# Reordering the end of the attention phase on the tensor, scalar and vector engines, ahead of the MLP

A Trainium2 kernel in raw Bass, reviewed for correctness before it was run.

## The reference

~~~python
import jax, jax.numpy as jnp
from jax import lax
import numpy as np
D_MODEL = 1024
BATCH = 1
SEQ = 512
DEPTH = 2
HEAD_DIM = 64
N_GROUPS = 4
GROUP_WIDTH = D_MODEL // N_GROUPS
D_MIX = N_GROUPS * GROUP_WIDTH
A_Q_HEADS = GROUP_WIDTH // HEAD_DIM
A_KV_HEADS = 2
D_Q_HEADS = GROUP_WIDTH // HEAD_DIM
D_KV_HEADS = 2
B_HEADS = GROUP_WIDTH // HEAD_DIM
C_HEADS = GROUP_WIDTH // HEAD_DIM
CONV_WIDTH = 3
WINDOW = 128
BLOCK = 128
GRID_W = 64
AXIS_DIM = HEAD_DIM // 2
ROPE_THETA = 10000.0
D_FF = 4 * D_MODEL
LN_EPS = 1e-5
RMS_EPS = 1e-6
DN_ALPHA = (2 * DEPTH) ** 0.25
DN_BETA = (8 * DEPTH) ** -0.25
NEG_INF = -1e30
SPLIT_SIZES = (
    A_Q_HEADS * HEAD_DIM, A_KV_HEADS * HEAD_DIM, A_KV_HEADS * HEAD_DIM,
    GROUP_WIDTH, GROUP_WIDTH, GROUP_WIDTH,
    GROUP_WIDTH,
    D_Q_HEADS * HEAD_DIM, D_KV_HEADS * HEAD_DIM, D_KV_HEADS * HEAD_DIM,
)
D_IN_PROJ = 2048
kernel_name = 'hymba_style_hybrid_encoder'
def layer_norm(x, g, b):
    xf = x.astype(jnp.float32)
    mu = jnp.mean(xf, axis=-1, keepdims=True)
    var = jnp.mean(jnp.square(xf - mu), axis=-1, keepdims=True)
    return ((xf - mu) * lax.rsqrt(var + LN_EPS) * g + b).astype(x.dtype)
def rms_norm(x, g):
    xf = x.astype(jnp.float32)
    return (xf * lax.rsqrt(jnp.mean(jnp.square(xf), axis=-1, keepdims=True) + RMS_EPS) * g).astype(x.dtype)
def split_columns(h):
    parts, start = [], 0
    for size in SPLIT_SIZES:
        parts.append(h[..., start:start + size])
        start += size
    return parts
def split_heads(t, n_heads):
    return t.reshape(t.shape[0], t.shape[1], n_heads, HEAD_DIM)
def windowed_gqa_sink(q, k, v, sink):
    b_, s_, hq, hd = q.shape
    hkv = k.shape[2]
    g_ = hq // hkv
    nblk = s_ // BLOCK
    qb = q.reshape(b_, nblk, BLOCK, hkv, g_, hd)
    def windows(t):
        tp = jnp.pad(t, ((0, 0), (BLOCK, BLOCK), (0, 0), (0, 0))).reshape(b_, nblk + 2, BLOCK, hkv, hd)
        return jnp.concatenate([tp[:, :-2], tp[:, 1:-1], tp[:, 2:]], axis=2)
    kw, vw = windows(k), windows(v)
    scores = jnp.einsum('bnqkgd,bnskd->bnkgqs', qb, kw, preferred_element_type=jnp.float32) * (hd ** -0.5)
    q_pos = jnp.arange(s_).reshape(nblk, BLOCK)
    k_pos = (jnp.arange(nblk)[:, None] - 1) * BLOCK + jnp.arange(3 * BLOCK)[None, :]
    dist = jnp.abs(q_pos[:, :, None] - k_pos[:, None, :])
    valid = (dist <= WINDOW) & ((k_pos >= 0) & (k_pos < s_))[:, None, :]
    slopes = jnp.exp2(-8.0 * jnp.arange(1, hq + 1, dtype=jnp.float32) / hq).reshape(hkv, g_)
    bias = -slopes[None, :, :, None, None] * dist.astype(jnp.float32)[:, None, None, :, :]
    scores = jnp.where(valid[:, None, None], scores + bias, NEG_INF)
    sink_col = jnp.broadcast_to(sink.astype(jnp.float32).reshape(hkv, g_, 1, 1), scores.shape[:-1] + (1,))
    probs = jax.nn.softmax(jnp.concatenate([scores, sink_col], axis=-1), axis=-1)[..., :-1]
    out = jnp.einsum('bnkgqs,bnskd->bnqkgd', probs.astype(v.dtype), vw)
    return out.reshape(b_, s_, hq * hd)
def short_conv_mixer(u, gate_b, gate_c, conv_w):
    z = gate_c * u
    y = lax.conv_general_dilated(
        z, conv_w[:, None, :], window_strides=(1,),
        padding=((CONV_WIDTH // 2, CONV_WIDTH // 2),),
        dimension_numbers=('NWC', 'WIO', 'NWC'),
        feature_group_count=z.shape[-1])
    return gate_b * y
def fourier_mixer(u):
    b_, s_, c_ = u.shape
    ug = u.astype(jnp.float32).reshape(b_, s_, C_HEADS, c_ // C_HEADS)
    y = jnp.fft.fft2(ug, axes=(1, 3), norm='ortho').real
    return y.reshape(b_, s_, c_).astype(u.dtype)
def rotate_half_axis(seg, ang):
    m = ang.shape[-1]
    c = jnp.cos(ang)[None, :, None, :]
    s = jnp.sin(ang)[None, :, None, :]
    x1, x2 = seg[..., :m], seg[..., m:]
    return jnp.concatenate([x1 * c - x2 * s, x2 * c + x1 * s], axis=-1)
def axial_rope(t, ang_row, ang_col):
    tf = t.astype(jnp.float32)
    out = jnp.concatenate([rotate_half_axis(tf[..., :AXIS_DIM], ang_row),
                           rotate_half_axis(tf[..., AXIS_DIM:], ang_col)], axis=-1)
    return out.astype(t.dtype)
def dense_gqa_blocks(q, k, v):
    b_, s_, hq, hd = q.shape
    hkv = k.shape[2]
    g_ = hq // hkv
    nblk = s_ // BLOCK
    qb = q.reshape(b_, nblk, BLOCK, hkv, g_, hd).transpose(1, 0, 2, 3, 4, 5)
    def one_block(q_blk):
        sc = jnp.einsum('bqkgd,bskd->bkgqs', q_blk, k, preferred_element_type=jnp.float32) * (hd ** -0.5)
        p = jax.nn.softmax(sc, axis=-1)
        return jnp.einsum('bkgqs,bskd->bqkgd', p.astype(v.dtype), v)
    out = lax.map(one_block, qb)
    return out.transpose(1, 0, 2, 3, 4, 5).reshape(b_, s_, hq * hd)
def setup_inputs(seed: int = 0) -> dict:
    key = jax.random.key(seed)
    ks = jax.random.split(key, 16)
    f32 = jnp.float32
    nrm = lambda k, shape: jax.random.normal(k, shape, dtype=f32)
    return {
        'x': nrm(ks[0], (BATCH, SEQ, D_MODEL)),
        'ln_in_g': 1.0 + 0.02 * nrm(ks[1], (D_MODEL,)),
        'ln_in_b': 0.02 * nrm(ks[2], (D_MODEL,)),
        'w_in': nrm(ks[3], (DEPTH, D_MODEL, D_IN_PROJ)) * D_MODEL ** -0.5,
        'conv_w': nrm(ks[4], (DEPTH, CONV_WIDTH, GROUP_WIDTH)) * CONV_WIDTH ** -0.5,
        'sink': 0.5 * nrm(ks[5], (DEPTH, A_Q_HEADS)),
        'qn_g': 1.0 + 0.02 * nrm(ks[6], (DEPTH, HEAD_DIM)),
        'kn_g': 1.0 + 0.02 * nrm(ks[7], (DEPTH, HEAD_DIM)),
        'grp_g': 1.0 + 0.02 * nrm(ks[8], (DEPTH, D_MIX)),
        'w_out': nrm(ks[9], (DEPTH, D_MIX, D_MODEL)) * (D_MIX ** -0.5) * DN_BETA,
        'ln1_g': 1.0 + 0.02 * nrm(ks[10], (DEPTH, D_MODEL)),
        'ln1_b': 0.02 * nrm(ks[11], (DEPTH, D_MODEL)),
        'w1': nrm(ks[12], (DEPTH, D_MODEL, D_FF)) * (D_MODEL ** -0.5) * DN_BETA,
        'w2': nrm(ks[13], (DEPTH, D_FF, D_MODEL)) * (D_FF ** -0.5) * DN_BETA,
        'ln2_g': 1.0 + 0.02 * nrm(ks[14], (DEPTH, D_MODEL)),
        'ln2_b': 0.02 * nrm(ks[15], (DEPTH, D_MODEL)),
    }
def reference(x, ln_in_g, ln_in_b, w_in, conv_w, sink, qn_g, kn_g, grp_g, w_out,
              ln1_g, ln1_b, w1, w2, ln2_g, ln2_b):
    f32 = jnp.float32
    b_, s_, _ = x.shape
    rows = s_ // GRID_W
    row_idx = jnp.repeat(jnp.arange(rows), GRID_W)
    col_idx = jnp.tile(jnp.arange(GRID_W), rows)
    inv_freq = ROPE_THETA ** (-jnp.arange(0, AXIS_DIM, 2, dtype=f32) / AXIS_DIM)
    ang_row = row_idx.astype(f32)[:, None] * inv_freq[None, :]
    ang_col = col_idx.astype(f32)[:, None] * inv_freq[None, :]
    h = layer_norm(x, ln_in_g, ln_in_b)
    for l in range(DEPTH):
        proj = h @ w_in[l]
        a_q, a_k, a_v, b_u, b_b, b_c, c_u, d_q, d_k, d_v = split_columns(proj)
        out_a = windowed_gqa_sink(split_heads(a_q, A_Q_HEADS), split_heads(a_k, A_KV_HEADS),
                                  split_heads(a_v, A_KV_HEADS), sink[l])
        out_b = short_conv_mixer(b_u, b_b, b_c, conv_w[l])
        out_c = fourier_mixer(c_u)
        qd = axial_rope(rms_norm(split_heads(d_q, D_Q_HEADS), qn_g[l]), ang_row, ang_col)
        kd = axial_rope(rms_norm(split_heads(d_k, D_KV_HEADS), kn_g[l]), ang_row, ang_col)
        out_d = dense_gqa_blocks(qd, kd, split_heads(d_v, D_KV_HEADS))
        g = grp_g[l]
        mix = jnp.concatenate(
            [rms_norm(o, g[i * GROUP_WIDTH:(i + 1) * GROUP_WIDTH])
             for i, o in enumerate((out_a, out_b, out_c, out_d))], axis=-1)
        h = layer_norm(DN_ALPHA * h + mix @ w_out[l], ln1_g[l], ln1_b[l])
        ffn = jnp.square(jax.nn.relu(h @ w1[l])) @ w2[l]
        h = layer_norm(DN_ALPHA * h + ffn, ln2_g[l], ln2_b[l])
    return h
_drawn_inputs = setup_inputs
def setup_inputs(seed=0):
    import zlib
    import numpy as np
    out = dict(_drawn_inputs(seed))
    spreads = {}
    factors = {'sink': 8.0, 'qn_g': 8.0, 'kn_g': 8.0, 'grp_g': 5.751}
    for name, (base, spread) in spreads.items():
        noise = np.random.default_rng([zlib.crc32(name.encode()), seed]).standard_normal(out[name].shape)
        drawn = base * np.exp(spread * noise) if base else spread * noise
        out[name] = __import__('jax').numpy.asarray(drawn.astype(out[name].dtype))
    for name, factor in factors.items():
        out[name] = (out[name] * factor).astype(out[name].dtype)
    return out
~~~

## The kernel before

This version passed the check below.

Parts that the change does not touch are left out, as marked.

~~~python
import math
from contextlib import ExitStack
import numpy as np
import concourse.bass as bass
from concourse import mybir
F32 = mybir.dt.float32
F32R = mybir.dt.float32r
ALU = mybir.AluOpType
ACT = mybir.ActivationFunctionType
AX_X = mybir.AxisListType.X
P = 128
D_MODEL = 1024
SEQ = 512
DEPTH = 2
HEAD_DIM = 64
GROUP = 256
D_FF = 4 * D_MODEL
WINDOW = 128
GRID_W = 64
AXIS_DIM = HEAD_DIM // 2
ROPE_THETA = 10000.0
LN_EPS = 1e-5
RMS_EPS = 1e-6
ALPHA = (2 * DEPTH) ** 0.25
A_HEADS = 4
TOK = SEQ // P
KT = D_MODEL // P
BANK = 512
BLOCK = 2048
RAW = 2
RING = 4
PARTS = 4
PART = BLOCK // PARTS
IN_BLOCKS = 2 * D_MODEL // (BLOCK // KT)
OUT_BLOCKS = 4
CHUNKS = D_FF // D_MODEL
CHUNK_BLOCKS = 8
MLP0 = IN_BLOCKS + OUT_BLOCKS
BLOCKS = MLP0 + CHUNKS * CHUNK_BLOCKS
MLP_G0 = 48
HALF_TOK = SEQ // 2
HALF_KT = KT // 2
CHUNK_G = 22
CHUNK_OPERANDS = 11
W0, W1, W2, W3, B11, T1, T2, B22, T3, B21, T4 = range(CHUNK_OPERANDS)
SLOT = (0, 1, 2, 3, 0, 1, 2, 3, 1, 0, 2)
RELEASED = {W2: 0, W3: 0, B11: 2, T1: 4, T2: 6, B22: 8, T3: 12, B21: 10, T4: 14}
NEXT_RELEASED = (18, 20)
A11, A12, A22, S1, S2, S3, S4 = range(7)
CHUNK_ADDS = 14
LANDED = (MLP0 // RAW + 2 * CHUNKS, MLP0 // RAW + 3 * CHUNKS)
QK = GROUP + P
QK_HEADS = QK // HEAD_DIM
UNITS = 32
HALF = SEQ // 2 + 1
COL_CONV, COL_GRP, COL_HEADS, COL_SINK = 0, 6, 10, 14
N_COLS = 18
PER_LAYER = dict(
# ... lines 59 to 80 left out
STAGES = 4
PAIRS = UNITS // 2
EARLY = 3
# ... lines 84 to 95 left out
SIDE_STEPS = {-1: [("s", 0)]}
# ... lines 97 to 101 left out
SIDE = sum((SIDE_STEPS[_step] for _step in sorted(SIDE_STEPS)), [])
FIRST_OF = {}
# ... lines 104 to 113 left out
def build(nc, x_in, w_in, cols_in, rows_in, qk_gain_in, rope_in, dist_in, dft_in, head_dft_in, ident_first_in, out):
    ctx = ExitStack()
    with ctx:
        sems = {}
        def sem(name):
            sems[name] = ctx.enter_context(nc.semaphore(name))
# ... lines 120 to 210 left out
        bank = [ctx.enter_context(nc.psum_tensor(f"bank{i}", [P, BANK], F32)) for i in range(8)]
# ... lines 212 to 330 left out
        def _(pe):
            pe.wait_ge(ident_landed, 16)
            pe.wait_ge(const_set, 2)
            def three(dst, s_hi, s_lo, m_hi, m_lo, first, last):
                pe.matmul(dst, s_hi, m_hi, start=first, stop=False)
                pe.matmul(dst, s_hi, m_lo, start=False, stop=False)
                return pe.matmul(dst, s_lo, m_hi, start=False, stop=last)
            def turn_half(l, which, t, half):
                wait(pe, l, "normed", 2 * TOK * which + 2 * t + half + 1)
                for c in range(4):
# ... lines 341 to 343 left out
            def turn(l, t):
                if t >= 1:
                    wait(pe, l, "h_lo", 2 * (t - 1) + 2)
                turn_half(l, 0, t, 0)
                turn_half(l, 0, t, 1)
            def w_cols(b, kt, width, c0, n):
                o = kt * width + c0
# ... lines 351 to 375 left out
            for l in range(DEPTH):
# ... lines 377 to 500 left out
                for kv in range(2):
                    turn_keys(bank[6 + kv], dk_twice, kv)
                def side(k):
                    item = SIDE[k]
                    b = bank[6 + k % 2]
# ... lines 506 to 531 left out
                            last = three(b[:], mix_hi[:, c, t * P:(t + 1) * P], mix_lo[:, c, t * P:(t + 1) * P],
                                         *w_cols(IN_BLOCKS + g, j, D_MODEL, n * BANK, BANK), j == 0, j == 1)
                        last.then_inc(sems["products"], 1)
                def turn_stream(t):
                    name, n = {1: ("prob_copied", UNITS), 2: ("mix_lo", 10), 3: ("added", 32)}[t]
                    wait(pe, l, name, n)
                    turn_half(l, 1, t, 0)
                    turn_half(l, 1, t, 1)
                for ct in range(2):
                    wait(pe, l, "freq_copied", ct + 1)
                    done = 0
                    for which, n, at in ((0, HALF // 2 + 1, 0), (1, HALF // 2 - 1, HALF + 1), (0, HALF // 2, 1), (1, HALF // 2, HALF)):
                        last = pe.matmul(bank[4 + ct][:, at:at + 2 * n - 1:2], head_dft[:, which, :],
                                         freq[:, ct, done:done + n], start=True, stop=True)
                        done += n
                    last.then_inc(sems["mixed"], 1)
                side(0)
                def turn_inverse(q):
                    wait(pe, l, "inv_widened", q + 1)
                    for j in range(2):
                        last = pe.transpose(bank[4 + q % 2][:, GROUP + j * P:GROUP + (j + 1) * P], inv_wide[:, j * P:(j + 1) * P], ident)
                    last.then_inc(sems["inv_turned"], 1)
                def sum_quad(q):
                    wait(pe, l, "out_square_added", q + 1)
                    pe.matmul(bank[4 + q % 2][:, GROUP:GROUP + 1], head_square[:, 0:P], ones[:], start=True, stop=True)\
                      .then_inc(sems["quad_sum"], 1)
                def turn_probs(u):
                    _, _, _, _, k0, k1 = unit(u)
                    wait(pe, l, "probs", u + 1)
                    if u >= 2:
                        wait(pe, l, "prob_copied", u - 1)
                    for i in range(k1 - k0):
                        last = pe.transpose(bank[2 + u % 2][:, i * P:(i + 1) * P], stage[:, u % STAGES, i * P:(i + 1) * P], ident)
                    last.then_inc(sems["prob_turned"], 1)
                def take_values(p):
                    in_d, j, _, _, k0, k1 = unit(2 * p)
                    wait(pe, l, "prob_copied", 2 * p + 2)
                    if p == 0:
                        wait(pe, l, "fourier_out", 2)
                    if p % 2 == 0 and p >= 4:
                        wait(pe, l, "square_mean", 2 + p // 2 - 1)
                    for i in range(k1 - k0):
                        for kv in range(2):
                            d = slice(kv * HEAD_DIM, (kv + 1) * HEAD_DIM)
                            v = dv[:, k0 + i, d] if in_d else tk[:, k0 + i, 2 * P + kv * HEAD_DIM:2 * P + (kv + 1) * HEAD_DIM]
                            done = pe.matmul(bank[4 + (p // 2) % 2][d, j * P:(j + 1) * P], v, pT[p % 2][:, kv, i * P:(i + 1) * P],
                                             start=(i == 0), stop=(i == k1 - k0 - 1))
                            if i == k1 - k0 - 1:
                                done.then_inc(sems["attended"], 1)
                for p in range(PAIRS):
                    for u in pair(p):
                        if u >= 2:
                            scores(u)
                    for k in sides_of(p):
                        side(k)
                    if p >= 3 and p % 2:
                        take_values(p - 3)
                        take_values(p - 2)
                    if quad_scaled_in(p) is not None:
                        turn_inverse(quad_scaled_in(p))
                    for u in pair(p - 1):
                        turn_probs(u)
                    if quad_high_in(p) is not None:
                        sum_quad(quad_high_in(p))
                wait(pe, l, "probs", UNITS)
                turn_half(l, 1, 0, 0)
                take_values(PAIRS - 2)
                for u in pair(PAIRS - 1):
                    turn_probs(u)
                sum_quad(6)
                turn_half(l, 1, 0, 1)
                take_values(PAIRS - 1)
                turn_inverse(7)
                last_sides = list(sides_of(PAIRS))
                side(last_sides[0])
                side(last_sides[1])
                sum_quad(7)
                turn_stream(1)
                side(last_sides[2])
                side(last_sides[3])
                def hidden(m, kt, t0, t1, first, last):
                    s_hi, s_lo = w_cols(m // 2, kt, 2 * P, (m % 2) * P, P)
                    c = slice(t0 * P, t1 * P)
                    return three(bank[m][:, c], s_hi, s_lo, h_hi[:, kt, c], h_lo[:, kt, c], first, last)
                def operand_ready(c, i):
                    pe.wait_ge(sems["w_lo"], operand(l, c, i + 1))
                def hidden_tile(c, m):
                    if m % 2 == 0:
                        operand_ready(c, m // 2)
                    for kt in range(KT):
                        last = hidden(m, kt, 0, TOK, kt == 0, kt == KT - 1)
                    last.then_inc(sems["products"], 1)
                def half_product(a, b, dst, t, kt, first):
                    q = slice(t * P, (t + 1) * P)
                    s_hi, s_lo = hid_hi[:, kt, a, q], hid_lo[:, kt, a, q]
                    m_hi, m_lo = w_cols(SLOT[b], kt, BANK, 0, BANK)
                    start, stop, goes_on = first and kt == 0, kt == HALF_KT - 1, not first
                    pe.matmul(bank[dst + t][:], s_hi, m_hi, start=start, stop=False, skip_group_check=goes_on)
                    pe.matmul(bank[dst + t][:], s_hi, m_lo, start=False, stop=False, skip_group_check=goes_on)
                    done = pe.matmul(bank[dst + t][:], s_lo, m_hi, start=False, stop=stop, skip_group_check=goes_on)
                    if kt == HALF_KT - 1:
                        done.then_inc(sems["products"], 1)
                def halves(c, last_chunk):
                    def added(n):
                        pe.wait_ge(sems["added"], l * PER_LAYER["added"] + c * CHUNK_ADDS + (32 + n))
                    def hidden_ready(n):
                        pe.wait_ge(sems["hidden_lo"], l * 12 * CHUNKS + c * 12 + n)
                    operand_ready(c, B11)
                    for t in range(2):
                        pe.wait_ge(sems["relu"], l * 32 + c * KT + (6 + t + 1))
                        for kt in range(HALF_KT):
                            if t == 0:
                                hidden_ready(3 * kt + 1)
                            half_product(A11, B11, 6, t, kt, True)
                    operand_ready(c, T1)
                    for kt in range(HALF_KT):
                        hidden_ready(3 * kt + 3)
                        for t in range(2):
                            half_product(S1, T1, 4, t, kt, True)
                    for a, b, dst, first, n in ((S2, T2, 6, False, 1), (S4, B22, 4, False, 3), (A12, B21, 2, True, None),
                                                (S3, T3, 6, False, 5), (A22, T4, 6, False, 11)):
                        operand_ready(c, b)
                        for t in range(2):
                            if n is not None:
                                added(n + t)
                            for kt in range(HALF_KT):
                                if last_chunk and l < DEPTH - 1 and b == T4 and (t, kt) == (0, 3):
                                    turn(l + 1, 0)
                                half_product(a, b, dst, t, kt, first)
                def hidden_early(m):
                    if m % 2 == 0:
                        operand_ready(0, m // 2)
                    for kt in range(KT):
                        if m == EARLY - 1 and kt == 2:
                            turn_stream(3)
                        hidden(m, kt, 0, 2, kt == 0, kt == KT - 1)
                wait(pe, l, "h_lo", 8 + 4)
                hidden_early(0)
                hidden_early(1)
                turn_stream(2)
                hidden_early(2)
                wait(pe, l, "h_lo", 8 + 8)
                for m in range(EARLY):
                    for kt in range(KT):
                        last = hidden(m, kt, 2, 4, kt == 0, kt == KT - 1)
                    last.then_inc(sems["products"], 1)
# ... lines 678 to 691 left out
        def _(act):
# ... lines 693 to 702 left out
            def split_gained_half(l, b, j, released):
# ... lines 704 to 706 left out
                act.activation(w_hi[:, b % RING, c], w_raw[:, b % RAW, c], ACT.Copy, scale=cols[:, g:g + 1])\
                   .then_inc(sems["w_hi" if j else "gained_hi"], 1)
            def stream_high(l, which, t, half):
                wait(act, l, "turned", 8 * which + 2 * t + half + 1)
                src, dst = turned_half(which, t, half)
# ... lines 712 to 734 left out
            split_part(0, 0, 1)
            stream_high(0, 0, 0, 0)
            stream_high(0, 0, 0, 1)
            act.wait_ge(w_landed[0], 16)
            split_part(0, 0, 2)
# ... lines 740 to 749 left out
            with act.Fori(0, DEPTH) as l:
                for t in range(1, TOK):
                    stream_high(l, 0, t, 0)
                    stream_high(l, 0, t, 1)
                split(l, 2)
                split(l, 3)
# ... lines 756 to 826 left out
                    wait(act, l, "mixed", ct + 1)
                    act.copy(sine[:, ct, :], bank[4 + ct][:, HALF:SEQ]).then_inc(sems["sine_copied"], 1)
                def copy_inverse(q):
                    wait(act, l, "inv_turned", q + 1)
                    if q >= 1:
                        wait(act, l, "head_out", q)
                    act.copy(inv_rows[:], bank[4 + q % 2][:, GROUP:]).then_inc(sems["inv_copied"], 1)
                def square_head_out(q):
                    wait(act, l, "head_out", q + 1)
                    if q >= 1:
                        wait(act, l, "quad_sum", q)
                    act.activation(head_square[:], head_out[:, q % 2, :], ACT.Square).then_inc(sems["out_square"], 1)
                def mix_high_quad(q):
                    src, dst = quad_out(q)
                    act.copy(mix_hi[dst], src).then_inc(sems["mix_hi"], 1)
                def split_half(b, half, released):
                    if half == 0:
                        act.wait_ge(w_landed[b % RAW], l * (16 * LANDED[b % RAW]) + 16 * (b // RAW + 1))
                        wait(act, l, "products", released)
                    c = slice(half * BLOCK // 2, (half + 1) * BLOCK // 2)
                    done = act.copy(w_hi[:, b % RING, c], w_raw[:, b % RAW, c])
                    if half == 1:
                        done.then_inc(sems["w_hi"], 1)
                def copy_turned(u):
                    _, _, _, _, k0, k1 = unit(u)
                    wait(act, l, "prob_turned", u + 1)
                    if u >= 4:
                        wait(act, l, "attended", u - 3)
                    act.copy(pT[(u // 2) % 2][:, u % 2, 0:(k1 - k0) * P], bank[2 + u % 2][:, 0:(k1 - k0) * P]).then_inc(sems["prob_copied"], 1)
                def stream_high_tile(t):
                    stream_high(l, 1, t, 0)
                    stream_high(l, 1, t, 1)
                for p in range(PAIRS):
                    if quad_high_in(p) is not None:
                        square_head_out(quad_high_in(p))
                    for u in pair(p):
                        if u >= 2:
                            exponents(u)
                    if p in (0, 1):
                        wait(act, l, "fourier_out", p + 1)
                        wait(act, l, "square_sum", 1)
                        square(p, co[:, p, :])
                        act.copy(mix_hi[:, 2 + p, :], co[:, p, :]).then_inc(sems["mix_hi"], 1)
                    if quad_high_in(p) is not None:
                        mix_high_quad(quad_high_in(p))
                    if quad_scaled_in(p) is not None:
                        copy_inverse(quad_scaled_in(p))
                    for u in pair(p - 1):
                        copy_turned(u)
                    if p in (2, 4):
                        j = p // 2 - 1
                        wait(act, l, "mix_lo", 2)
                        wait(act, l, "dq_copied", j + 1)
                        act.copy(dq_even[:, j, :], dq[:, j, :]).then_inc(sems["dq_hi"], 1)
                        act.copy(dq_odd[:, j, :], dq[:, j, :]).then_inc(sems["dq_hi"], 1)
                    if p in (3, 5):
                        split_gained_half(l, 11, (p - 3) // 2, 16)
                    if p in (6, 7):
                        split_half(12, p - 6, 24)
                    if p in (9, 10):
                        split_half(13, p - 9, 32)
                square_head_out(6)
                mix_high_quad(6)
                for u in pair(PAIRS - 1):
                    copy_turned(u)
                copy_inverse(7)
                stream_high_tile(0)
                def row_moments(i, t, n_added):
                    junk = y[:].rearrange("p a n -> p (a n)")
                    if i:
                        wait(act, l, "row_square", i)
                    wait(act, l, "added", n_added)
                    act.activation(junk, x[:, t, :], ACT.Copy, accum_out=row_sum[:, i:i + 1]).then_inc(sems["row_sum"], 1)
                    wait(act, l, "row_sum", i + 1)
                    act.activation(neg_mean[:, i:i + 1], row_sum[:, i:i + 1], ACT.Copy, scale=-1.0 / D_MODEL).then_inc(sems["neg_mean"], 1)
                    wait(act, l, "neg_mean", i + 1)
                    act.activation(junk, x[:, t, :], ACT.Square, bias=neg_mean[:, i:i + 1], accum_out=row_square[:, i:i + 1])\
                       .then_inc(sems["row_square"], 1)
                wait(act, l, "head_out", 8)
                mix_high_quad(7)
                square_head_out(7)
                stream_high_tile(1)
                row_moments(0, 2, 30)
                row_moments(1, 3, 32)
                stream_high_tile(2)
                stream_high_tile(3)
                def chunk(c, last):
                    def squared(m):
                        act.wait_ge(sems["products"], l * PER_LAYER["products"] + c * CHUNK_G + (MLP_G0 + m + 1))
                        if m >= 2:
                            act.wait_ge(sems["hidden_hi"], l * (12 * CHUNKS) + c * 12 + 3 * (m // 2 - 1) + 2)
                            if m % 2 == 0:
                                act.wait_ge(sems["hidden_sum"], l * (16 * CHUNKS) + c * 16 + 4 * (m // 2))
                            else:
                                act.wait_ge(sems["hidden_lo"], l * (12 * CHUNKS) + c * 12 + 3 * (m // 2 - 1) + 2)
                        act.activation(y[:, m % 2, :], bank[m][:], ACT.Relu, scale=ALPHA ** -0.5).then_inc(sems["relu"], 1)
                        act.wait_ge(sems["relu"], l * 32 + c * KT + (m + 1))
                        act.activation(y[:, m % 2, :], y[:, m % 2, :], ACT.Square).then_inc(sems["hidden_square"], 1)
                        act.wait_ge(sems["hidden_square"], l * 32 + c * KT + (m + 1))
                    def first_quarter(i):
                        act.copy(hid_hi[:, i, A11, :], y[:, 0, 0:HALF_TOK]).then_inc(sems["hidden_hi"], 1)
                    def other_quarters(i):
                        act.copy(hid_hi[:, i, A12:A22 + 1, :], y[:, 1, :].rearrange("p (a n) -> p a n", a=2)).then_inc(sems["hidden_hi"], 1)
                    def sums(i):
                        act.wait_ge(sems["hidden_sum"], l * (16 * CHUNKS) + c * 16 + 4 * (i + 1))
                        act.copy(hid_hi[:, i, S1:S4 + 1, :], hid_sum[:]).then_inc(sems["hidden_hi"], 1)
                    split_in_chunk(l, c, W2)
                    for i in range(HALF_KT):
                        squared(2 * i)
                        first_quarter(i)
                        if i >= 2:
                            split_in_chunk(l, c, (T1, T2)[i - 2])
                        squared(2 * i + 1)
                        other_quarters(i)
                        if i == 0:
                            split_in_chunk(l, c, W3)
                        sums(i)
                        if i == 0:
                            split_in_chunk(l, c, B11)
                    for i in (B22, T3, B21, T4):
                        split_in_chunk(l, c, i)
                    if not last:
                        for i in range(2):
                            split_of_next_chunk(l, c, i)
                with act.Fori(0, CHUNKS - 1) as c:
                    chunk(c, False)
                chunk(CHUNKS - 1, True)
                def split_parts(b, raw):
                    wait(act, l + 1, "products", NEXT_RELEASED[b] - CHUNK_G)
                    for part in range(PARTS):
                        split_part(l + 1, b, part, raw)
                def spread_rows(which):
                    for half in range(2):
                        c = slice(which * D_MODEL + half * BANK, which * D_MODEL + (half + 1) * BANK)
                        act.copy(bank[2 * which + half][:], rows[:, c]).then_inc(rows_spread, 1)
                with act.If(l > DEPTH - 2):
                    act.wait_ge(sems["rows"], 16 * 2 * DEPTH)
                    spread_rows(0)
                def second_moments(t):
                    if t == 0:
                        wait(act, l, "hidden_lo", 12 * CHUNKS)
                    row_moments(2 + t, t, 32 + CHUNK_ADDS * (CHUNKS - 1) + (8, 9, 12)[t] + 1)
                second_moments(0)
                with act.If(l < DEPTH - 1):
                    act.wait_ge(third_landed, (l + 1) * (48 * CHUNKS))
                    split_parts(0, w_third[:])
                second_moments(1)
                with act.If(l < DEPTH - 1):
                    act.wait_ge(w_landed[1], (l + 1) * (16 * LANDED[1]) + 16)
                    split_parts(1, w_raw[:, 1, :])
                    stream_high(l + 1, 0, 0, 0)
                    stream_high(l + 1, 0, 0, 1)
                    second_moments(2)
                with act.If(l > DEPTH - 2):
# ... lines 981 to 989 left out
        def _(dve):
# ... lines 991 to 1075 left out
            def normalise_first(l, t):
                centre(2 * l + 1, t, first_of_layer(l, t))
                scale(2 * l + 1, t)
            def low_half(l, which, t, half):
                wait(dve, l, "h_hi", 8 * which + 2 * t + half + 1)
                src, dst = turned_half(which, t, half)
                dve.tensor_tensor(h_lo[dst], src, h_hi[dst].bitcast(F32), ALU.subtract).then_inc(sems["h_lo"], 1)
            def stream_low(l, which, t):
                low_half(l, which, t, 0)
                low_half(l, which, t, 1)
            def input_stats(t):
                dve.wait_ge(x_landed[t], 16)
# ... lines 1088 to 1113 left out
            row_stats(1, 0)
            low_half(0, 0, 0, 0)
            row_stats(1, 1)
            variance(1, 4, 2, LN_EPS)
            low_half(0, 0, 0, 1)
            first_norm(1)
            input_stats(2)
            stream_low(0, 0, 1)
            first_norm(2)
            input_stats(3)
            stream_low(0, 0, 2)
            first_norm(3)
            with dve.Fori(0, DEPTH) as l:
                dve.wait_ge(sems["param"], l * 32 + 32)
                stream_low(l, 0, 3)
                split(l, 2)
                split(l, 3)
# ... lines 1131 to 1216 left out
                def invert_quad(q):
# ... lines 1218 to 1221 left out
                    dve.reciprocal(inv[:, b, :], p_sum[:, b, :]).then_inc(sems["inv_denom"], 1)
                def scale_quad(q):
                    b = q % 2
                    wait(dve, l, "attended", 4 * q + 4)
# ... lines 1226 to 1258 left out
                        dve.tensor_reduce(neg_mx[:, sl], bank[u % 2][:, 0:n], AX_X, ALU.max, negate=True).then_inc(sems["neg_max"], 1)
                row_maximum(0)
                row_maximum(1)
                mix_low(0, 0, bo[:, 0, :])
                mix_low(0, 1, bo[:, 1, :])
                def side(k):
                    item = SIDE[k]
                    b = bank[6 + k % 2]
                    if item[0] == "s":
                        g = item[1]
                        wait(dve, l, "square_sum", g + 1)
                        mean_square(mean_sq[:, g, :], b[:, 0:TOK], g)
                    elif item[0] == "w":
                        _, g, t, n = item
                        wait(dve, l, "products", 16 + adds_before(k) + 1)
                        if n == 0:
                            wait(dve, l, "group_rstd", g + 1 if g < 2 else 2 + 4 * (g - 2) + t + 1)
                        if last_add(k):
                            wait(dve, l, "added", last_add(k))
                        xs = x[:, t, n * BANK:(n + 1) * BANK]
                        dve.scalar_tensor_tensor(out=xs, in0=b[:], scalar=group_r[:, g, t:t + 1], in1=xs, op0=ALU.mult, op1=ALU.add)\
                           .then_inc(sems["added"], 1)
                        if g == 3:
                            if t < 2:
                                wait(dve, l, "added", adds_before(k) + 1)
                                row_stats(t, n)
                                if n == 1:
                                    variance(t, l * 6 + (8 + 2 * t + 2), first_of_layer(l, t))
                for kv in range(2):
                    wait(dve, l, "k_hi", 2 + kv + 1)
                    dve.tensor_tensor(dk_lo[:, kv, :], bank[6 + kv][:], dk_hi[:, kv, :].bitcast(F32), ALU.subtract)\
                       .then_inc(sems["k_lo"], 1)
                side(0)
                for ct in range(2):
                    wait(dve, l, "sine_copied", ct + 1)
                    cosine, o = bank[4 + ct], co[:, ct, :]
                    dve.tensor_tensor(o[:, 1:HALF - 1], cosine[:, 1:HALF - 1], sine[:, ct, :], ALU.subtract).then_inc(sems["fourier_step"], 1)
                    dve.tensor_tensor(o[:, SEQ - 1:HALF - 1:-1], cosine[:, 1:HALF - 1], sine[:, ct, :], ALU.add).then_inc(sems["fourier_step"], 1)
                    dve.tensor_copy(o[:, 0:HALF:HALF - 1], cosine[:, 0:HALF:HALF - 1]).then_inc(sems["fourier_out"], 1)
                for p in range(PAIRS):
                    if quad_mean_in(p) is not None:
                        mean_quad(quad_mean_in(p))
                    for u in pair(p):
                        if u >= 2:
                            row_maximum(u)
                        if u % 2 == 0:
                            for k in sides_of(p):
                                if SIDE[k][0] == "s":
                                    side(k)
                    for k in sides_of(p):
                        if SIDE[k][0] == "w":
                            side(k)
                    if quad_high_in(p) is not None:
                        mix_low_quad(quad_high_in(p))
                    if quad_inverted_in(p) is not None:
                        invert_quad(quad_inverted_in(p))
                    if quad_scaled_in(p) is not None:
                        scale_quad(quad_scaled_in(p))
                    if p in (4, 6):
                        split_gained_half(l, 11, (p - 4) // 2)
                    if p == 14:
                        normalise_first(l, 0)
                invert_quad(7)
                mix_low_quad(6)
                normalise_first(l, 1)
                mean_quad(6)
                scale_quad(7)
                stream_low(l, 1, 0)
                last_sides = list(sides_of(PAIRS))
                side(last_sides[0])
                mix_low_quad(7)
                side(last_sides[1])
                mean_quad(7)
                stream_low(l, 1, 1)
                side(last_sides[2])
                side(last_sides[3])
                k = 2 * l + 1
                variance_of_squares(l, 0, 2)
                centre(k, 2, None, False, 0)
                scale(k, 2)
                variance_of_squares(l, 1, 3)
                centre(k, 3, None, False, 1)
                scale(k, 3)
                wait(dve, l, "w_lo", 14)
                stream_low(l, 1, 2)
                stream_low(l, 1, 3)
                def chunk(c, last):
                    quarter = {A11: y[:, 0, 0:HALF_TOK], A12: y[:, 1, 0:HALF_TOK], A22: y[:, 1, HALF_TOK:SEQ]}
                    a21 = y[:, 0, HALF_TOK:SEQ]
                    def hidden_high(n):
                        dve.wait_ge(sems["hidden_hi"], l * (12 * CHUNKS) + c * 12 + n)
                    def first_quarter(i):
                        hidden_high(3 * i + 1)
                        dve.tensor_tensor(hid_lo[:, i, A11, :], quarter[A11], hid_hi[:, i, A11, :].bitcast(F32), ALU.subtract)\
                           .then_inc(sems["hidden_lo"], 1)
                    def other_quarters(i):
                        def sum_(dst, a, b, op, after):
                            if after is not None:
                                dve.wait_ge(sems["hidden_sum"], l * (16 * CHUNKS) + c * 16 + 4 * i + after)
                            dve.tensor_tensor(hid_sum[:, dst - S1, :], a, b, op).then_inc(sems["hidden_sum"], 1)
                        so_far = {k: hid_sum[:, k - S1, :] for k in (S1, S2)}
                        if i:
                            dve.wait_ge(sems["hidden_lo"], l * (12 * CHUNKS) + c * 12 + 3 * i)
                        dve.wait_ge(sems["hidden_square"], l * 32 + c * KT + 2 * i + 2)
                        sum_(S1, a21, quarter[A22], ALU.add, None)
                        sum_(S3, quarter[A11], a21, ALU.subtract, None)
                        sum_(S2, so_far[S1], quarter[A11], ALU.subtract, 1)
                        sum_(S4, quarter[A12], so_far[S2], ALU.subtract, 3)
                        hidden_high(3 * i + 2)
                        dve.tensor_tensor(hid_lo[:, i, A12:A22 + 1, :], y[:, 1, :].rearrange("p (a n) -> p a n", a=2),
                                          hid_hi[:, i, A12:A22 + 1, :].bitcast(F32), ALU.subtract).then_inc(sems["hidden_lo"], 1)
                        hidden_high(3 * i + 3)
                        dve.tensor_tensor(hid_lo[:, i, S1:S4 + 1, :], hid_sum[:], hid_hi[:, i, S1:S4 + 1, :].bitcast(F32),
                                          ALU.subtract).then_inc(sems["hidden_lo"], 1)
                    def add(n):
                        p, t = n // 2, n % 2
                        ready, dst, half, tile, before = ((1, 6, 0, 0, None), (3, 4, 1, 2, None), (5, 6, 1, 0, None), (7, 4, 1, 0, 4),
                                                          (9, 2, 0, 0, 0), (11, 6, 1, 2, 2), (13, 6, 0, 2, None))[p]
                        dve.wait_ge(sems["products"], l * PER_LAYER["products"] + c * CHUNK_G + (MLP_G0 + 8 + ready + t))
                        dve.wait_ge(sems["added"], l * PER_LAYER["added"] + c * CHUNK_ADDS + (32 if before is None else 32 + before + t + 1))
                        xs = x[:, tile + t, half * BANK:(half + 1) * BANK]
                        dve.tensor_tensor(xs, bank[dst + t][:], xs, ALU.add).then_inc(sems["added"], 1)
                    def stats_of(tile, half, after):
                        wait(dve, l, "added", 32 + CHUNK_ADDS * (CHUNKS - 1) + after + 1)
                        row_stats(tile, half)
                    def variance_of_stats(t, n_stats, n_moments):
                        variance(t, l * 6 + (12 + n_stats), l * 3 + (6 + n_moments))
                    def low(*operands):
                        for i in operands:
                            split_in_chunk(l, c, i)
                    low(W2)
                    first_quarter(0)
                    other_quarters(0)
                    low(W3)
                    first_quarter(1)
                    low(B11)
                    other_quarters(1)
                    sum_weights(l, c, T1)
                    first_quarter(2)
                    low(T1)
# ... lines 1399 to 1428 left out
                    with dve.If(l < DEPTH - 1):
# ... lines 1430 to 1436 left out
                        scale(k, 1)
                        stream_low(l + 1, 0, 0)
                        add(12)
                        stats_of(3, 1, 11)
# ... lines 1441 to 1443 left out
                        centre(k, 2, None, False, 4)
                        stream_low(l + 1, 0, 1)
                        for part in range(PARTS):
                            split_part(l + 1, 1, part)
# ... lines 1448 to 1451 left out
                        centre(k, 3, l * 3 + (6 + 1))
                        stream_low(l + 1, 0, 2)
                        scale(k, 3)
                    with dve.If(l > DEPTH - 2):
# ... lines 1456 to 1585 left out
def lay_out(x, ln_in_g, ln_in_b, w_in, conv_w, sink, qn_g, kn_g, grp_g, w_out, ln1_g, ln1_b, w1, w2, ln2_g, ln2_b):
# ... lines 1587 to 1629 left out
    qk_gain = np.stack([np.concatenate([np.tile(a["qn_g"][l], 4), np.tile(a["kn_g"][l], 2)])
# ... lines 1631 to 1655 left out
def kernel(**inputs):
# ... lines 1657 to 1660 left out
    for name, array in lay_out(**inputs).items():
        arrays[f"in_{name}"] = np.ascontiguousarray(array)
        args.append(nc.dram_tensor(f"in_{name}", array.shape, mybir.dt.from_np(array.dtype), kind="ExternalInput").ap())
    out = nc.dram_tensor("out_h", (TOK, P, D_MODEL), F32, kind="ExternalOutput").ap()
# ... lines 1665 to 1668 left out
~~~

## The change

The change shortens the end of each layer's attention phase by giving each engine ready work while the last head quad goes through its chain. The tensor engine turns the last probabilities and runs tile 2's two output-projection products before it takes the last values and sums quad 6. Quad 7's square sum moves behind the first product of tile 3. The scalar and vector engines split their work on tile 0's transposed halves to match, so half 0 goes before quad 7's scaling and half 1 after it.

~~~diff
--- before.py
+++ after.py
@@ -594,21 +594,21 @@
                     if quad_high_in(p) is not None:
                         sum_quad(quad_high_in(p))
                 wait(pe, l, "probs", UNITS)
                 turn_half(l, 1, 0, 0)
-                take_values(PAIRS - 2)
                 for u in pair(PAIRS - 1):
                     turn_probs(u)
-                sum_quad(6)
-                turn_half(l, 1, 0, 1)
-                take_values(PAIRS - 1)
-                turn_inverse(7)
                 last_sides = list(sides_of(PAIRS))
                 side(last_sides[0])
                 side(last_sides[1])
-                sum_quad(7)
+                sum_quad(6)
+                take_values(PAIRS - 2)
+                take_values(PAIRS - 1)
+                turn_inverse(7)
+                turn_half(l, 1, 0, 1)
                 turn_stream(1)
                 side(last_sides[2])
+                sum_quad(7)
                 side(last_sides[3])
                 def hidden(m, kt, t0, t1, first, last):
                     s_hi, s_lo = w_cols(m // 2, kt, 2 * P, (m % 2) * P, P)
                     c = slice(t0 * P, t1 * P)
@@ -889,9 +889,9 @@
                 mix_high_quad(6)
                 for u in pair(PAIRS - 1):
                     copy_turned(u)
                 copy_inverse(7)
-                stream_high_tile(0)
+                stream_high(l, 1, 0, 0)
                 def row_moments(i, t, n_added):
                     junk = y[:].rearrange("p a n -> p (a n)")
                     if i:
                         wait(act, l, "row_square", i)
@@ -904,8 +904,9 @@
                        .then_inc(sems["row_square"], 1)
                 wait(act, l, "head_out", 8)
                 mix_high_quad(7)
                 square_head_out(7)
+                stream_high(l, 1, 0, 1)
                 stream_high_tile(1)
                 row_moments(0, 2, 30)
                 row_moments(1, 3, 32)
                 stream_high_tile(2)
@@ -1321,16 +1322,17 @@
                 invert_quad(7)
                 mix_low_quad(6)
                 normalise_first(l, 1)
                 mean_quad(6)
-                scale_quad(7)
-                stream_low(l, 1, 0)
+                low_half(l, 1, 0, 0)
                 last_sides = list(sides_of(PAIRS))
                 side(last_sides[0])
+                side(last_sides[1])
+                scale_quad(7)
                 mix_low_quad(7)
-                side(last_sides[1])
+                low_half(l, 1, 0, 1)
+                stream_low(l, 1, 1)
                 mean_quad(7)
-                stream_low(l, 1, 1)
                 side(last_sides[2])
                 side(last_sides[3])
                 k = 2 * l + 1
                 variance_of_squares(l, 0, 2)
~~~

## The check

The check is the build for the chip, then a run in the instruction-level simulator with its race detector on. The run must end, and the outputs must be finite and agree with the reference within bounds. The ways it can end:

A. it passes
B. a data race: two accesses to the same memory (SBUF, PSUM or DRAM) that nothing orders, a PSUM bank conflict among them
C. a semaphore race: a wait that different increments can meet, or an increment or clear that is not ordered with a wait and can change what the wait sees
D. deadlock or hang: instructions wait on each other for ever, whether the build finds the cycle, the simulator stops, or the run times out
E. NaN or inf turns up in an output or on the way
F. wrong values: finite, but they differ from the reference by more than the check allows
G. a read of memory that was never written or still holds another tile's data, or an access out of bounds
H. the build refuses the kernel: no space, an operand or instruction that the hardware rules do not allow, or a check of the builder such as low-precision accumulation
I. the chip stops the program with an error

## The review, before the run

The change only moves calls. Arithmetic, shapes and the set of increments are unchanged. The risks are a wait cycle, or a hazard that the old order covered silently.

**Counts.** Each semaphore fed by a moved call keeps its order:
- `turned`, `h_hi` and `h_lo` still go (0,0), (0,1), tile 1.
- `products` and `added` still follow the four last sides in order.
- `quad_sum` is still 6 then 7, and `attended` is still pair 14 then 15.

No threshold changes meaning.

**Wait cycle, traced through the tail.**
- PE: `turn_half(l, 1, 0, 0)` needs `probs` 32 and the tile 0 norm made at p == 14.
- `turn_probs(30)` and `(31)` need `prob_copied` 29 and 30. ACT gives those in its p = 15 trip.
- Sides 0 and 1 are tile 2 of group 3. They need quad 6's mix, and banks 6/7 freed by adds from inside the loop.
- DVE issues `mix_low_quad(6)` before it can block in `mean_quad(6)`, so sides 0 and 1 can run and `sum_quad(6)` follows.
- `take_values(15)` needs `prob_copied` 32. ACT's `copy_turned(30)` and `(31)` wait for `attended` 27 and 28. Pair 13 gives those inside the loop, so they do not need pair 14.
- `turn_inverse(7)` releases `copy_inverse(7)`, then `stream_high(l, 1, 0, 0)`, then DVE's `low_half(l, 1, 0, 0)`. Nothing on PE before `turn_inverse(7)` needs DVE past `mean_quad(6)`.
- DVE then runs sides 0 and 1 and `scale_quad(7)` (`attended` 32). That gives `head_out` 8, which ACT awaits before `mix_high_quad(7)`.
- `square_head_out(7)` needs `quad_sum` 7, already given.
- `stream_high(l, 1, 0, 1)` and tile 1 need PE transposes that wait only on norms and `prob_copied`.
- DVE's `mean_quad(7)` needs `sum_quad(7)`, now behind PE's side 2. That side needs `mix_low_quad(7)` and the add of side 0, both earlier on DVE. No cycle.

**Banks 2/3.** `turn_probs` waits for the copies of units 28 and 29. `turn_stream(1)` waits for `prob_copied` 32. Safe.

**pT.** Pair 15 overwrites pair 13's buffer behind `attended` 27/28. Pair 14 uses the other buffer, so delaying `take_values(14)` past those copies is harmless.

**Bank 4.** `sum_quad(6)` writes column 256. The attended values and inverse there were read to make `head_out` 7, which precedes `out_square_added` 7. Safe.

**Bank 5.** Pairs 14 and 15 are quad 7. `take_values(14)` waits for `square_mean` 8, which is `mean_quad(5)`'s read. `turn_inverse(7)` is still behind it. `sum_quad(7)` waits on squares of `head_out` 8, after `copy_inverse(7)` and `scale_quad(7)` have read the bank. The accumulation groups there have closed.

**Lost implication.** `h_lo` 12 used to follow `mean_quad(7)` on DVE and no longer does. `hidden_early(0)` and `(1)` write banks 0 and 1, and need only the low halves. The next writer of banks 4/5 appears to be `turn_stream(2)`: besides `mix_lo` 10, its `turn_half` waits for tile 2's `normed`. DVE's `scale(k, 2)` is after `mean_quad(7)` and side 3, so that read stays covered.

**Banks 0/1.** `probs` 32 is waited before half 0, so half 1 may come later freely. The MLP overwrite waits for `h_lo` 12.

**head_square.** `square_head_out(7)` still waits for `quad_sum` 7.

**head_out on DVE.** `mix_low_quad(7)` now directly follows `scale_quad(7)`. Its high part comes from ACT after `head_out` 8, which should order the same-engine read.

**group_r.** Side 2 directly follows `mean_quad(7)`, but waits for `group_rstd` 10.

**x.** Tile 2's adds come earlier; the reader `row_moments(0, 2, 30)` waits for `added` 30.

**Numerics and build rules.** No operand, dtype or accumulation order changes.

Least trust: the unshown preambles of PE's `side`, and whichever engine makes `out_square_added` and `inv_widened`. PE now reaches sides 0 and 1 earlier, so their mix waits must be explicit. The same generic code serves the loop's sides, which supports that. In every placement tried for the two unshown producers the order has no cycle.

Chances: A 0.91, B 0.03, C 0.01, D 0.03, E 0.003, F 0.01, G 0.003, H 0.003, I 0.001.

Forecast: A

## The result

The version passed the check. It also gave the right result on a Trainium2 chip.

## An earlier try

An earlier version of this change failed with a data race:

~~~text
PsumBankConflict: PSUM bank conflict (core 0): Activation READ(bank5) and the earlier PE WRITE(bank5) both use PSUM bank 5, partitions 0-31, and nothing orders them: the earlier instruction is PE instruction #955 and engine Activation is only synchronized with PE instructions through #944. Two engines may not access one 2048-byte PSUM bank within the same 32-partition quadrant at the same time, reads included and whether or not their bytes overlap (here partitions 0-63 on PE and 0-127 on Activation): the bank is one single-ported RAM per partition and the hardware does not arbitrate. On trn2 the NEFF runs to completion and NRT reports TRAINIUM_NC_ERROR_TYPE_PSUM_COLLISION (NRT_EXEC_COMPLETED_WITH_ERR, code 1004), a colliding read can return corrupted data and a colliding Activation or DVE write is mostly dropped; measured for every pairing of a PE write, an Activation read or write and a DVE read or write in one block, clean across quadrants and across banks. Order the two with a semaphore wait, or put them on different banks. (neuron-cc's scheduler fences such pairs, in a pass concourse does not run; Tile serializes the accesses to each PSUM bank.)
[cut]
~~~

From that version to this one:

~~~diff
--- before.py
+++ after.py
@@ -595,21 +595,21 @@
                         sum_quad(quad_high_in(p))
                 wait(pe, l, "probs", UNITS)
                 turn_half(l, 1, 0, 0)
                 for u in pair(PAIRS - 1):
                     turn_probs(u)
                 last_sides = list(sides_of(PAIRS))
                 side(last_sides[0])
                 side(last_sides[1])
                 sum_quad(6)
-                turn_inverse(7)
                 take_values(PAIRS - 2)
                 take_values(PAIRS - 1)
+                turn_inverse(7)
                 turn_half(l, 1, 0, 1)
                 turn_stream(1)
                 side(last_sides[2])
                 sum_quad(7)
                 side(last_sides[3])
                 def hidden(m, kt, t0, t1, first, last):
                     s_hi, s_lo = w_cols(m // 2, kt, 2 * P, (m % 2) * P, P)
                     c = slice(t0 * P, t1 * P)
                     return three(bank[m][:, c], s_hi, s_lo, h_hi[:, kt, c], h_lo[:, kt, c], first, last)
~~~

## Which parts matter

Each of these was run through the same check:

- the change without its part at lines 598 to 604 (from `take_values(PAIRS - 2)`) of the kernel before: failed with a data race ("PsumBankConflict: PSUM bank conflict (core 0): PE WRITE(bank4) and the earlier DVE READ(bank4) both use PSUM bank 4, partitions 0-31, and nothing orders them: the earlier instruction is DVE instruction #258 and engine PE is only synchronized with DVE instructions through #253. Two engines may not access one 2048-byte PSUM bank within the same 32-partition quadrant at the same time, reads included and whether or not their bytes overlap (here partitions 0-127 on DVE and 0-127 on PE): the bank is one single-ported RAM per partition and the hardware does not")
- the change without its part at lines 608 to 611 (from `sum_quad(7)`) of the kernel before: deadlocked ("DeadlockException: Deadlock detected! / simulate(): machine quiescent with 16 timeline(s) still parked — deadlock: /   core 0 I-1842: parked on DeviceAcquire { device: Engine { engine: PE, component: WAIT_STAGE }, role: OTHER, parts: DeviceParts { mask: 65535, mode: 0 } }")
- the change without its part at lines 893 to 893 (from `stream_high_tile(0)`) of the kernel before: failed with a data race ("RaceCondition: Single-core race (core 0) / WRITE(h_hi_50) without proper synchronization with prior op WRITE(h_hi_50) which is Activation instruction #169, but this WRITE is only synchronized with Activation instructions through #168. / Prior Instruction I-6432 : ACT TensorCopy wait:S[turned]>=R[Activation_tmp_6429] out=[dt.float32r@h_hi_50_set+2048:[[4096, 128], [512, 4], [1, 128]]] in=[dt.float32@bank1_set:[[512, 128], [1, 512]]]  update:S[h_hi]++1")

## Why

**Bank 5 at the tail decides most.** `take_values` writes `bank[4 + (p // 2) % 2]`. For pairs 14 and 15 that is bank 5, columns 0 to 255. `turn_inverse(7)` writes `bank[4 + q % 2]`, also bank 5, from column 256. ACT's `copy_inverse(7)` reads that bank on all 128 partitions after `wait(act, l, "inv_turned", q + 1)`.

In the passing order both `take_values` calls precede `turn_inverse(7)` on PE. Matmuls complete in program order, so the eighth `inv_turned` also covers every value matmul.

The earlier try differed only by having `turn_inverse(7)` first. It failed with "Activation READ(bank5) and the earlier PE WRITE(bank5)", with 0-63 on PE, which is the `d` slice of `kv` 0. The columns were disjoint, but a collision is judged per bank and 32-partition quadrant, as the Trainium skill's page "PSUM — Partial Sum Buffer" states.

The next PE write to bank 5 among the moved calls is `sum_quad(7)`. It waits for `out_square_added` 8, and the square behind that is made on ACT after `copy_inverse(7)` and after `head_out` 8.

**No wait cycle.**
- PE runs the first two last sides before `sum_quad(6)`. They use banks 6 and 7 once each, and those banks are freed by adds inside the loop. DVE blocks in `mean_quad(6)` only after `mix_low_quad(6)`. A third side before `sum_quad(6)` would reuse side 0's bank, whose add follows `mean_quad(6)` on DVE, and that would close a cycle (not run).
- ACT now puts `stream_high(l, 1, 0, 1)` after `wait(act, l, "head_out", 8)`. DVE's `low_half(l, 1, 0, 1)` waits for `h_hi` 8 + 1 + 1 = 10, and it stands after `scale_quad(7)`, which makes `head_out` 8. Before `scale_quad(7)` it would wait for ACT while ACT waited for `scale_quad(7)` (not run).

**A lost implication.** The `h_lo` 12 that PE waits for used to be made after `mean_quad(7)` on DVE and is now made before it. By reading, `turn_stream(2)` is still covered: `turn_half` waits for `normed` 8 + 4 + 1 = 13, and tile 2 is scaled on DVE after `mean_quad(7)` and both sides.

**The runs with a part left out** broke the move in half, so they show that its parts belong together. They do not test single orderings.
- Without the part at 598 to 604, the old calls stay and the new ones are added. PE then calls `sum_quad(6)` twice. The second call's wait is already met, so by reading it is the unordered 128-partition write to bank 4 beside DVE's read.
- Without the part at 608 to 611, PE has neither `sum_quad(6)`, the last `take_values` calls nor `turn_inverse(7)`. PE reaches `sum_quad(7)` and waits for the squares of quad 7. On ACT those come from `square_head_out(7)`, which stands behind `copy_inverse(7)`. That call waits for an eighth `inv_turned`, which PE no longer makes. The tool text names PE's wait stage, not the semaphore.
- Without the part at 893, ACT calls `stream_high_tile(0)` and later `stream_high(l, 1, 0, 1)`. Half 1 of tile 0 is then written twice. Read in elements, offset 2048 is row 4 of 8, which is half 1. The detector reported a write of `h_hi` that is not ordered after this ACT write; by reading, it is ACT's second write of the half.

**Not settled.** No run leaves out the vector engine's part. `mean_quad`, part of `scale_quad`, PE's waits in `side` and the makers of `inv_widened` and `out_square_added` are not shown. For those the pass itself is the evidence.

## On a chip

The simulator pass left open whether the PSUM accesses would also stay apart on silicon; the result shown says the version gave the right result on a Trainium2 chip. The Trainium skill's PSUM page says a colliding read can be wrong near the edge of the overlap even without an error, so one right result does not replace the ordering argument. Whether the new order saves time is shown by nothing here.

## The review in hindsight

The forecast was right. The deciding step was the bank 5 paragraph, which placed pairs 14 and 15 in that bank and noted "`turn_inverse(7)` is still behind it". The earlier try, which swaps exactly these calls, failed on bank 5.

The review did not say why that order matters: among the waits shown on ACT up to `copy_inverse(7)`, `inv_turned` is the only one that covers the value writes of pairs 14 and 15, and `copy_inverse` reads the bank on all 128 partitions.

The wait-cycle trace also held. It put `mix_low_quad(6)` before `mean_quad(6)` on DVE, saw that sides 0 and 1 need nothing later, and placed `scale_quad(7)` before the `head_out` 8 that ACT awaits. It left unsaid that `low_half(l, 1, 0, 1)` must come after `scale_quad(7)` because ACT's half 1 now follows that wait.

The note on the lost `h_lo` implication was a useful check, closed by the `normed` wait of `turn_half`. The places named for least trust depend on lines left out, and no run isolates them.

## What to carry to other kernels

When calls on one engine are reordered, list for each semaphore increment the earlier writes it silently covers, and check that each reader's bank is still fully covered by the increment it waits for. Judge PSUM by bank and quadrant: in the earlier try, writes to other columns of the bank that ACT was reading were enough to fail. A move made of a deletion and an insertion must be applied whole: half of it gave duplicate writes in two runs and a missing producer in the third.
